# Depthwise convolution on the Vector engine: running tap sums kept in PSUM banks instead of SBUF

A Trainium2 kernel in raw Bass, reviewed for correctness before it was run.

## The reference

~~~python
import math
import jax, jax.numpy as jnp
from jax import lax
import numpy as np
D_MODEL = 1024
BATCH = 1
SEQ = 512
DEPTH = 2
CHUNK = 64
Q_BLOCK = 128
N_MIXERS = 2
N_CONV_LAYERS = (DEPTH + 1) // 2
N_ATTN_LAYERS = DEPTH // 2
CONV_WIDTH = 31
N_HEADS = 8
HEAD_DIM = D_MODEL // N_HEADS // 2
V_DIM = 2 * HEAD_DIM
N_GROUPS = 4
EXPERTS_PER_GROUP = 8
N_EXPERTS = N_GROUPS * EXPERTS_PER_GROUP
TOP_K = 2
D_EXPERT = D_MODEL // 2
ROW_BLOCK = 256
EPS = 1e-6
kernel_name = "hybrid_conv_diffattn_hmoe"
def rms_norm(x, g):
    xf = x.astype(jnp.float32)
    y = xf * lax.rsqrt(jnp.mean(xf * xf, axis=-1, keepdims=True) + EPS)
    return (y * g.astype(jnp.float32)).astype(x.dtype)
def layer_norm(x, g, b):
    xf = x.astype(jnp.float32)
    mu = jnp.mean(xf, axis=-1, keepdims=True)
    var = jnp.mean(jnp.square(xf - mu), axis=-1, keepdims=True)
    y = (xf - mu) * lax.rsqrt(var + EPS)
    return (y * g.astype(jnp.float32) + b.astype(jnp.float32)).astype(x.dtype)
def lambda_init_fn(layer_idx):
    return 0.8 - 0.6 * math.exp(-0.3 * layer_idx)
def conformer_conv(h, w_in, b_in, dw, dw_b, ln_g, ln_b, w_out, b_out):
    u = h @ w_in + b_in
    a, g = jnp.split(u, 2, axis=-1)
    u = a * jax.nn.sigmoid(g)
    u = lax.conv_general_dilated(
        u, dw[:, None, :].astype(u.dtype), window_strides=(1,),
        padding=[(CONV_WIDTH - 1, 0)],
        dimension_numbers=("NWC", "WIO", "NWC"),
        feature_group_count=D_MODEL) + dw_b
    u = jax.nn.silu(layer_norm(u, ln_g, ln_b))
    return u @ w_out + b_out
def diff_attention(h, w_qkv, q_g, k_g, lq1, lk1, lq2, lk2, subln_g, w_o, lambda_init):
    B, S, _ = h.shape
    qkv = h @ w_qkv
    q, k, v = jnp.split(qkv, 3, axis=-1)
    q = rms_norm(q.reshape(B, S, N_HEADS, 2, HEAD_DIM), q_g) * (HEAD_DIM ** -0.5)
    k = rms_norm(k.reshape(B, S, N_HEADS, 2, HEAD_DIM), k_g)
    q = q.transpose(0, 2, 3, 1, 4)
    k = k.transpose(0, 2, 3, 1, 4)
    v = v.reshape(B, S, N_HEADS, V_DIM).transpose(0, 2, 1, 3)
    lam = (jnp.exp(jnp.sum(lq1.astype(jnp.float32) * lk1.astype(jnp.float32)))
           - jnp.exp(jnp.sum(lq2.astype(jnp.float32) * lk2.astype(jnp.float32)))
           + lambda_init)
    outs = []
    for start in range(0, S, Q_BLOCK):
        end = start + Q_BLOCK
        qb = q[:, :, :, start:end]
        kb = k[:, :, :, :end]
        vb = v[:, :, :end]
        s = jnp.einsum("bhcqd,bhckd->bhcqk", qb, kb).astype(jnp.float32)
        q_chunk = (start + jnp.arange(Q_BLOCK)) // CHUNK
        k_chunk = jnp.arange(end) // CHUNK
        mask = k_chunk[None, :] <= q_chunk[:, None]
        p = jax.nn.softmax(jnp.where(mask, s, -jnp.inf), axis=-1)
        a = p[:, :, 0] - lam * p[:, :, 1]
        outs.append(jnp.einsum("bhqk,bhkd->bhqd", a.astype(vb.dtype), vb))
    o = jnp.concatenate(outs, axis=2)
    o = rms_norm(o, subln_g) * (1.0 - lambda_init)
    o = o.transpose(0, 2, 1, 3).reshape(B, S, D_MODEL)
    return o @ w_o
def hierarchical_moe(h, w_grp, b_grp, w_exp, b_exp, w1, w3, w2):
    B, S, D = h.shape
    T = B * S
    hf = h.reshape(T, D)
    h32 = hf.astype(jnp.float32)
    grp_prob = jax.nn.softmax(h32 @ w_grp.astype(jnp.float32) + b_grp.astype(jnp.float32), axis=-1)
    grp_p, grp_idx = lax.top_k(grp_prob, 1)
    exp_logits = (h32 @ w_exp.astype(jnp.float32) + b_exp.astype(jnp.float32)
                  ).reshape(T, N_GROUPS, EXPERTS_PER_GROUP)
    sel = jnp.take_along_axis(exp_logits, grp_idx[:, :, None], axis=1)[:, 0]
    top_p, top_j = lax.top_k(jax.nn.softmax(sel, axis=-1), TOP_K)
    gates = grp_p * top_p / jnp.sum(top_p, axis=-1, keepdims=True)
    experts = grp_idx * EXPERTS_PER_GROUP + top_j
    A = T * TOP_K
    flat_e = experts.reshape(-1)
    order = jnp.argsort(flat_e)
    e_sorted = flat_e[order]
    tok_sorted = order // TOP_K
    gate_sorted = gates.reshape(-1)[order]
    counts = jnp.bincount(flat_e, length=N_EXPERTS)
    starts = jnp.cumsum(counts) - counts
    padded = (counts + ROW_BLOCK - 1) // ROW_BLOCK * ROW_BLOCK
    pad_ends = jnp.cumsum(padded)
    pad_starts = pad_ends - padded
    dest = pad_starts[e_sorted] + jnp.arange(A) - starts[e_sorted]
    n_blocks = -(-A // ROW_BLOCK) + N_EXPERTS
    row_tok = jnp.zeros((n_blocks * ROW_BLOCK,), jnp.int32).at[dest].set(tok_sorted)
    block_e = jnp.minimum(
        jnp.searchsorted(pad_ends, jnp.arange(n_blocks) * ROW_BLOCK, side="right"),
        N_EXPERTS - 1)
    xb = hf[row_tok].reshape(n_blocks, ROW_BLOCK, D)
    def expert_block(args):
        xr, e = args
        return (jax.nn.silu(xr @ w1[e]) * (xr @ w3[e])) @ w2[e]
    yb = lax.map(expert_block, (xb, block_e)).reshape(n_blocks * ROW_BLOCK, D)
    y_assign = yb[dest] * gate_sorted[:, None].astype(yb.dtype)
    out = jnp.zeros((T, D), dtype=yb.dtype).at[tok_sorted].add(y_assign)
    return out.reshape(B, S, D)
def setup_inputs(seed: int = 0) -> dict:
    key = jax.random.key(seed)
    ks = iter(jax.random.split(key, 32))
    f32 = jnp.float32
    def nrm(shape, scale):
        return jax.random.normal(next(ks), shape, f32) * scale
    def gain(shape):
        return 1.0 + nrm(shape, 0.02)
    D, NC, NA = D_MODEL, N_CONV_LAYERS, N_ATTN_LAYERS
    return {
        "x": nrm((BATCH, SEQ, D), 1.0),
        "norm1_g": gain((DEPTH, D)),
        "norm2_g": gain((DEPTH, D)),
        "conv_w_in": nrm((NC, D, 2 * D), D ** -0.5),
        "conv_b_in": nrm((NC, 2 * D), 0.02),
        "conv_dw": nrm((NC, CONV_WIDTH, D), CONV_WIDTH ** -0.5),
        "conv_dw_b": nrm((NC, D), 0.02),
        "conv_ln_g": gain((NC, D)),
        "conv_ln_b": nrm((NC, D), 0.02),
        "conv_w_out": nrm((NC, D, D), D ** -0.5),
        "conv_b_out": nrm((NC, D), 0.02),
        "attn_w_qkv": nrm((NA, D, 3 * D), D ** -0.5),
        "attn_q_g": gain((NA, HEAD_DIM)),
        "attn_k_g": gain((NA, HEAD_DIM)),
        "attn_lq1": nrm((NA, HEAD_DIM), 0.1),
        "attn_lk1": nrm((NA, HEAD_DIM), 0.1),
        "attn_lq2": nrm((NA, HEAD_DIM), 0.1),
        "attn_lk2": nrm((NA, HEAD_DIM), 0.1),
        "attn_subln_g": gain((NA, V_DIM)),
        "attn_w_o": nrm((NA, D, D), D ** -0.5),
        "moe_w_grp": nrm((DEPTH, D, N_GROUPS), D ** -0.5),
        "moe_b_grp": nrm((DEPTH, N_GROUPS), 0.01),
        "moe_w_exp": nrm((DEPTH, D, N_EXPERTS), D ** -0.5),
        "moe_b_exp": nrm((DEPTH, N_EXPERTS), 0.01),
        "moe_w1": nrm((DEPTH, N_EXPERTS, D, D_EXPERT), D ** -0.5),
        "moe_w3": nrm((DEPTH, N_EXPERTS, D, D_EXPERT), D ** -0.5),
        "moe_w2": nrm((DEPTH, N_EXPERTS, D_EXPERT, D), D_EXPERT ** -0.5),
    }
def reference(x, norm1_g, norm2_g,
              conv_w_in, conv_b_in, conv_dw, conv_dw_b, conv_ln_g, conv_ln_b, conv_w_out, conv_b_out,
              attn_w_qkv, attn_q_g, attn_k_g, attn_lq1, attn_lk1, attn_lq2, attn_lk2, attn_subln_g, attn_w_o,
              moe_w_grp, moe_b_grp, moe_w_exp, moe_b_exp, moe_w1, moe_w3, moe_w2):
    for i in range(DEPTH):
        h = rms_norm(x, norm1_g[i])
        j = i // N_MIXERS
        if i % N_MIXERS == 0:
            mix = conformer_conv(h, conv_w_in[j], conv_b_in[j], conv_dw[j], conv_dw_b[j],
                                 conv_ln_g[j], conv_ln_b[j], conv_w_out[j], conv_b_out[j])
        else:
            mix = diff_attention(h, attn_w_qkv[j], attn_q_g[j], attn_k_g[j],
                                 attn_lq1[j], attn_lk1[j], attn_lq2[j], attn_lk2[j],
                                 attn_subln_g[j], attn_w_o[j], lambda_init_fn(i))
        x = x + mix
        h = rms_norm(x, norm2_g[i])
        x = x + hierarchical_moe(h, moe_w_grp[i], moe_b_grp[i], moe_w_exp[i], moe_b_exp[i],
                                 moe_w1[i], moe_w3[i], moe_w2[i])
    return x
_drawn_inputs = setup_inputs
def setup_inputs(seed=0):
    import zlib
    import numpy as np
    out = dict(_drawn_inputs(seed))
    spreads = {}
    factors = {'attn_q_g': 4.045,
     'attn_k_g': 3.078,
     'attn_lq1': 5.234,
     'attn_subln_g': 2.832,
     'moe_b_grp': 8.0,
     'moe_b_exp': 3.95}
    for name, (base, spread) in spreads.items():
        noise = np.random.default_rng([zlib.crc32(name.encode()), seed]).standard_normal(out[name].shape)
        drawn = base * np.exp(spread * noise) if base else spread * noise
        out[name] = __import__('jax').numpy.asarray(drawn.astype(out[name].dtype))
    for name, factor in factors.items():
        out[name] = (out[name] * factor).astype(out[name].dtype)
    return out
~~~

## The kernel before

This version passed the check below.

Parts that the change does not touch are left out, as marked.

~~~python
import math
from contextlib import ExitStack
import concourse.bass as bass
from concourse import mybir
F32 = mybir.dt.float32
F16 = mybir.dt.float16
BF16 = mybir.dt.bfloat16
I32 = mybir.dt.int32
ALU = mybir.AluOpType
ACT = mybir.ActivationFunctionType
AX = mybir.AxisListType
P = 128
D = 1024
T = 512
NT = T // P
NC = D // P
EPS = 1e-6
TAPS = 31
TAP_BUFS = 3
POOL_TAPS = 12
HEADS = 8
HEAD_DIM = 64
CHUNK = 64
GROUPS = 4
PER_GROUP = 8
EXPERTS = GROUPS * PER_GROUP
D_EXPERT = 512
ROUTES = GROUPS + EXPERTS
SLOTS = 64
ASSIGN = 2 * T
OVER = (ASSIGN - 1) // (SLOTS + 1)
TILES = EXPERTS + OVER
STEPS = T // SLOTS - 1
RING = 6
UNIT = 4096
BIG = 3.0e38
FAR = 1.0e6
LAYERS = 2
MIX_UNITS = (6, 8)
EXTRA = 2
MOE_UNITS = 3 * (EXPERTS - 1)
FIRST = (0, MIX_UNITS[0] + MOE_UNITS)
ROUTE_LOADS = 16 * (12 + 6 * LAYERS)
LAMBDA_INIT = 0.8 - 0.6 * math.exp(-0.3 * 1)
def trunk(nc, x, norm1_g, norm2_g, conv_w_in, conv_b_in, conv_dw, conv_dw_b, conv_ln_g, conv_ln_b,
# ... lines 46 to 49 left out
    def sb(name, shape, dt=F32):
        return ctx.enter_context(nc.sbuf_tensor(name, shape, dt))
    def sem(name):
        return ctx.enter_context(nc.semaphore(name))
    with ctx:
# ... lines 55 to 59 left out
        area3 = sb("area3", [P, UNIT])
        scratch = sb("scratch", [P, 5632])
        ident = sb("ident", [P, P])
        ones = sb("ones", [P, P])
# ... lines 64 to 78 left out
        b_route = sb("b_route", [1, LAYERS, ROUTES])
        chan = sb("chan", [P, NC, TAPS + 5])
        qk_g = sb("qk_g", [P, 2])
        sub_g = sb("sub_g", [P, 1])
# ... lines 83 to 91 left out
        banks2 = [ctx.enter_context(nc.psum_tensor(f"banks{2 * i}_{2 * i + 1}", [P, 2, 512], F32)) for i in range(4)]
        bank = [banks2[i // 2][:, i % 2, :] for i in range(8)]
        xn_dram = [nc.dram_tensor(f"xn_dram{l}", [2 * T, D // 2], F32, kind="Internal").ap() for l in range(LAYERS)]
        y_dram = [nc.dram_tensor(f"y_dram{l}", [2 * ASSIGN, D // 2], F32, kind="Internal").ap() for l in range(LAYERS)]
# ... lines 96 to 101 left out
        extra_loaded = [sem(f"extra_loaded{k}") for k in range(3)]
        dve_chain, dve_taps = sem("dve_chain"), sem("dve_taps")
        act_chain = sem("act_chain")
        pool_chain = sem("pool_chain")
        ssq_done, std_done, xn_done = sem("ssq_done"), sem("std_done"), sem("xn_done")
        rstd_done = sem("rstd_done")
        xt_ready, xt_taken = sem("xt_ready"), sem("xt_taken")
        x_done = sem("x_done")
        chan_ready, chan_taken = sem("chan_ready"), sem("chan_taken")
        glu_ready, gate_done, u_done = sem("glu_ready"), sem("gate_done"), sem("u_done")
        tap_made, tap_added, conv_done, sq_done = sem("tap_made"), sem("tap_added"), sem("conv_done"), sem("sq_done")
        stats_ready, ln_var, ln_std, ln_x, ln_done = sem("stats_ready"), sem("ln_var"), sem("ln_std"), sem("ln_x"), sem("ln_done")
        mix_ready = sem("mix_ready")
        xn_stored, logits_ready, exp_in, exp_done = sem("xn_stored"), sem("logits_ready"), sem("exp_in"), sem("exp_done")
        picks_done, ranks_ready, hot_done, lists_ready, lists_done = (
            sem("picks_done"), sem("ranks_ready"), sem("hot_done"), sem("lists_ready"), sem("lists_done"))
        qk_ready, qk_sq, qk_ss, qk_root, qk_rec, qk_rs_ready, qk_scaled, qk_done = (
            sem("qk_ready"), sem("qk_sq"), sem("qk_ss"), sem("qk_root"), sem("qk_rec"), sem("qk_rs_ready"),
            sem("qk_scaled"), sem("qk_done"))
        v_ready, v_done = sem("v_ready"), sem("v_done")
        s_ready, m_done, p_done, a_done = sem("s_ready"), sem("m_done"), sem("p_done"), sem("a_done")
        aT_ready, aT_done, o_ready, o_done, o_sq = sem("aT_ready"), sem("aT_done"), sem("o_ready"), sem("o_done"), sem("o_sq")
        on_std, on_done, oT_ready, oT_done = sem("on_std"), sem("on_done"), sem("oT_ready"), sem("oT_done")
        lam_sum, lam_exp = sem("lam_sum"), sem("lam_exp")
        names = ("xT_ready", "xT_taken", "up_ready", "silu_done", "h_done", "hid_ready", "hid_taken", "y_ready", "y_taken")
        main = [{n: sem(f"{n}_main{l}") for n in names} for l in range(LAYERS)]
        over = [{n: sem(f"{n}_over{l}") for n in names} for l in range(LAYERS)]
        xe_loaded = [[sem(f"xe_loaded{l}_{s}") for s in range(2)] for l in range(LAYERS)]
        y_stored = [[sem(f"y_stored{l}_{s}") for s in range(2)] for l in range(LAYERS)]
        over_xe = [sem(f"over_xe{l}") for l in range(LAYERS)]
        over_y = [sem(f"over_y{l}") for l in range(LAYERS)]
        over_w = [sem(f"over_w{l}") for l in range(LAYERS)]
        over_w2 = [sem(f"over_w2{l}") for l in range(LAYERS)]
        at_copied = [sem(f"at_copied{l}") for l in range(LAYERS)]
        at_copied_over = [sem(f"at_copied_over{l}") for l in range(LAYERS)]
        moe_over = sem("moe_over")
        waits_alone = sem("waits_alone")
        y_loaded = [sem(f"y_loaded{t}") for t in range(NT)]
        out_stored = sem("out_stored")
        def alone(eng):
            eng.sem_inc(waits_alone, 1)
        block = ctx.enter_context(nc.Block())
        def unit(n):
            return ring[:, n % RING, :]
        def loaded(eng, n):
            eng.wait_ge(unit_loaded[n % RING], 32 * (n // RING + 1))
        def cols_dram(w, c0, width=512):
            v = w[:, c0:c0 + width].rearrange("(h p j) n -> h p j n", h=2, j=4)
            return [v[h] for h in range(2)]
        def rows_dram(w, c0, width=512):
            v = w[:, c0:c0 + width].rearrange("(h c p) n -> h p c n", h=2, p=P)
            return [v[h] for h in range(2)]
        def w_chunks(n):
            return unit(n).rearrange("p (c n) -> p c n", c=NC)
        xn = area1[:].rearrange("p (t f) -> p t f", t=NT)
        sq_ct = area1[:].rearrange("p (c t) -> p c t", c=NC)
        uT = area2[:].rearrange("p (c t) -> p c t", c=NC)
        chan_rows = area3[0:TAPS + 5, 0:D]
        b_out = area3[0:1, 3072:3072 + D]
        PAD = TAPS - 1
        u_buf = [scratch[:, b * (T + PAD):(b + 1) * (T + PAD)] for b in range(2)]
        base = 2 * (T + PAD)
        sg = [scratch[:, base + b * T:base + (b + 1) * T] for b in range(2)]
        tap = [scratch[:, base + (2 + b) * T:base + (3 + b) * T] for b in range(TAP_BUFS)]
        pacc = [scratch[:, base + (5 + b) * T:base + (6 + b) * T] for b in range(2)]
        acc2 = scratch[:, base + 7 * T:base + 8 * T]
        ln_mu = area3[:, 1024:1024 + T]
        ln_r = area3[:, 1024 + T:1024 + 2 * T]
        ln_t = area3[:, 1024 + 2 * T:1024 + 3 * T]
        xe = [scratch[:, s * 512:(s + 1) * 512] for s in range(2)]
        xeT = [scratch[:, 1024 + s * 512:1536 + s * 512].rearrange("p (j h k) -> p j h k", j=4, h=2) for s in range(2)]
        s_sb = [scratch[:, 2048 + s * 512:2560 + s * 512] for s in range(2)]
        h_sb = [scratch[0:SLOTS, 3072 + s * 512:3584 + s * 512] for s in range(2)]
        hidT = [scratch[:, 4096 + s * 256:4352 + s * 256].rearrange("p (j k) -> p j k", j=4) for s in range(2)]
        y_sb = [scratch[:, 4608 + s * 512:5120 + s * 512] for s in range(2)]
        extra_units = (area3[:], hT[:].rearrange("p c t -> p (c t)"), area1[:])
        ahead_unit = area2[:]
        r2 = lambda a, n: scratch[:, 3264 + a:3264 + a + n]
        lg_g = r2(0, NT * GROUPS).rearrange("p (t g) -> p t g", t=NT)
        lg_e = r2(16, NT * EXPERTS)
        sel = r2(256, NT * EXPERTS).rearrange("p (t e) -> p t e", t=NT)
        tmp = r2(384, NT * EXPERTS).rearrange("p (t e) -> p t e", t=NT)
        picks = r2(512, 256)
        tmp2 = scratch[:, 1024:1280]
        pick = [r2(512 + 128 * k, 128).rearrange("p (t e) -> p t e", t=NT) for k in range(2)]
        both = r2(768, 64).bitcast(F16).rearrange("p (t e) -> p t e", t=NT)
        rank = r2(896, 128).rearrange("p (t e) -> p t e", t=NT)
        count = r2(1024, EXPERTS)
        tiles_e = r2(1056, EXPERTS)
        tiles_inc = r2(1088, EXPERTS)
        tiles_base = r2(1120, EXPERTS)
        cmp = r2(1152, EXPERTS * STEPS)
        g_eq = r2(1376, NT * GROUPS).rearrange("p (t g) -> p t g", t=NT)
        g_cand = r2(1392, NT * GROUPS).rearrange("p (t g) -> p t g", t=NT)
        g_dif = r2(1408, NT * GROUPS).rearrange("p (t g) -> p t g", t=NT)
        g_exp = r2(1424, NT * GROUPS).rearrange("p (t g) -> p t g", t=NT)
        v4 = lambda k: r2(1440 + NT * k, NT)
        v8 = lambda k: r2(1504 + 2 * NT * k, 2 * NT)
        over_cmp = r2(1600, OVER * EXPERTS)
        over_e = r2(2080, OVER + 1)
        list_f = r2(2100, TILES)
        list_pad = r2(2150, TILES)
        list_i = r2(2200, TILES).bitcast(I32)
        list_j = r2(2250, TILES).bitcast(I32)
        hot_slot = scratch[:, 2048:2048 + NT * P].bitcast(F16).rearrange("p (k s) -> p k s", k=2 * NT)
        hot_tile = scratch[:, 3072:3072 + NT * TILES].bitcast(F16).rearrange("p (k s) -> p k s", k=2 * NT)
        y_in = [(area1, area2)[t // 2][:, (t % 2) * 2048:(t % 2 + 1) * 2048] for t in range(NT)]
        ring3 = [area3[:, b * T:(b + 1) * T] for b in range(8)]
        qT, kT = ring3[0:2], ring3[2:4]
        vh = [r.rearrange("p (b f) -> p b f", b=NT) for r in ring3[4:6]]
        oh = [r.rearrange("p (b f) -> p b f", b=NT) for r in ring3[6:8]]
        oT = area2[:].rearrange("p (h t) -> p h t", h=HEADS)
        qk_sqb = [area1[:, c * T:(c + 1) * T] for c in range(2)]
        qk_rs_wide = [area1[:, (4 + c) * T:(5 + c) * T] for c in range(2)]
        qk_g_sb = [area1[:, (2 + c) * T:(3 + c) * T] for c in range(2)]
        p_sb = [scratch[:, b * 1024:(b + 1) * 1024].rearrange("p (c k) -> p c k", c=2) for b in range(3)]
        a_sb = [scratch[:, 3072 + b * 512:3584 + b * 512] for b in range(2)]
        aT = [scratch[:, 4096 + b * 512:4608 + b * 512] for b in range(2)]
        junk = scratch[:, 4608:5632]
        pairs = [(h, b) for h in range(HEADS) for b in range(NT)]
        score = banks2[0]
        qk_bank = [bank[2], bank[3]]
        ss_bank = bank[4][:, 0:4 * NT]
        rs_bank = [bank[4], bank[1]]
        v_bank, aT_bank, o_bank = bank[5], bank[6], bank[7]
        mx = scratch[:, 5120:5120 + 64].rearrange("p (i c) -> p i c", c=2)
        ps = scratch[:, 5184:5184 + 64].rearrange("p (i c) -> p i c", c=2)
        r1c = scratch[:, 5248:5248 + 32]
        o_ssq = scratch[:, 5280:5280 + 32]
        o_std = scratch[:, 5312:5312 + 32]
        o_r = scratch[:, 5344:5344 + 32]
        o_rn = scratch[:, 5376:5376 + 32]
        o_junk = scratch[:, 5408:5408 + P]
        qk_std = scratch[:, 5536:5536 + 4 * NT]
        qk_rs = scratch[:, 5552:5552 + 4 * NT]
        ahead = (0, 4)
        def mix_bank(l, k):
            return bank[k % 4 + 2 * l]
        logit_bank = (bank[5], bank[1])
        def attention_steps():
            for st in range(HEADS + 2):
                yield tuple(x if 0 <= x < HEADS else None for x in (st, st - 1, st - 2))
        neg_lam = small_at(12)
        lam_t = small_at(13, 4)
        N_PRE = (0, 2)
        N_MOE = (1, 3)
        @block.sync
        def _(sp):
            def load_unit(dst, halves, done):
                for h in range(2):
                    sp.dma_start(dst[h], halves[h]).then_inc(done, 16)
            def chunk_halves(u):
                return [u[:, h * UNIT // 2:(h + 1) * UNIT // 2].rearrange("p (c n) -> p c n", c=4) for h in range(2)]
# ... lines 255 to 258 left out
            def moe_weights(l, freed, meanwhile):
# ... lines 260 to 289 left out
                def over_tile(j, freed=None):
                    e = sp.value_load(ctl[0:1, bass.ds(j + 1, 1)], min_val=0, max_val=EXPERTS - 1)
                    for k, w in enumerate(expert_units(e)):
                        if freed:
                            sp.wait_ge(*freed[k])
                        load_unit(flat_halves(unit(n0 + MOE_UNITS + k)), w, over_w[l] if k < 2 else over_w2[l])
                with sp.If(n_over > 0):
                    over_tile(0, used(EXPERTS - 1))
# ... lines 298 to 309 left out
            mix_unit(1, cols_dram(w_in, D))
            sp.dma_start(chan_rows[0:TAPS, :], conv_dw[0]).then_inc(params_loaded, 16)
            for r, vec in enumerate((conv_dw_b, conv_ln_g, conv_ln_b)):
                sp.dma_start(chan_rows[TAPS + r:TAPS + r + 1, :], vec).then_inc(params_loaded, 16)
            sp.dma_start(chan_rows[TAPS + 3:TAPS + 5, :], conv_b_in[0].rearrange("(r n) -> r n", r=2)).then_inc(params_loaded, 16)
            sp.dma_start(b_out, conv_b_out).then_inc(params_loaded, 16)
            mix_unit(2, cols_dram(w_in, 512))
# ... lines 317 to 337 left out
            def qkv_unit(n):
                if n >= 3:
                    sp.wait_ge(done["up_ready" if n < 5 else "y_ready"], EXPERTS)
                mix_unit(n0 + n, cols_dram(w_qkv, qkv_cols[n]))
            moe_weights(0, [(glu_ready, 4)] * 2 + [(glu_ready, 8)] * 2 + [(mix_ready, 8)] * 2, lambda: qkv_unit(3))
# ... lines 343 to 357 left out
        def _(pool):
            g = nc.gpsimd
            linked = [0]
            def link(ins):
                linked[0] += 1
                ins.then_inc(pool_chain, 1)
                pool.wait_ge(pool_chain, linked[0])
            link(g.memset(ones[:], 1.0))
# ... lines 366 to 375 left out
            for b in range(2):
                link(g.memset(u_buf[b][:, 0:PAD], 0.0))
            link(g.iota(iota_slot[:].rearrange("p (a s) -> p a s", a=2), [[0, 2], [1, SLOTS]], base=0, channel_multiplier=0, allow_small_or_imprecise_dtypes=True))
            link(g.iota(iota_tile[:], [[1, TILES]], base=0, channel_multiplier=0, allow_small_or_imprecise_dtypes=True))
            link(g.iota(iota_exp[:], [[1, EXPERTS]], base=-99, channel_multiplier=0, allow_small_or_imprecise_dtypes=True))
            link(g.iota(steps[:], [[SLOTS, STEPS]], base=SLOTS, channel_multiplier=0, allow_small_or_imprecise_dtypes=True))
            link(g.iota(assign1[:], [[1, 2], [2 * P, NT]], base=1, channel_multiplier=2, allow_small_or_imprecise_dtypes=True))
            link(g.memset(ident[:], 0.0))
            link(g.affine_select(out=ident[:], in_=ident[:], compare_op=ALU.not_equal, fill=1.0, base=0,
                                 pattern=[[-1, P]], channel_multiplier=1))
            link(g.memset(ones16[:], 1.0))
            link(g.affine_select(out=before16[:], in_=ones16[:], compare_op=ALU.is_gt, fill=0.0, base=0,
                                 pattern=[[1, P]], channel_multiplier=-1))
            g.memset(step_count[:], 0.0).then_inc(consts_ready, 1)
            k = 0
            for ct in range(NC):
                for w in range(1, POOL_TAPS):
                    k += 1
                    pool.wait_ge(tap_made, ct * POOL_TAPS + w + 1)
                    if w > 1:
                        pool.wait_ge(tap_added, k - 1)
                    g.tensor_tensor(pacc[ct % 2], pacc[ct % 2], tap[(k - 1) % TAP_BUFS], ALU.add).then_inc(tap_added, 1)
            def moe_rows(l):
                m, o = main[l], over[l]
# ... lines 400 to 467 left out
        def _(act):
            a = nc.scalar
            linked = [0]
            def link(ins):
                linked[0] += 1
                ins.then_inc(act_chain, 1)
                act.wait_ge(act_chain, linked[0])
            act.wait_ge(consts_ready, 1)
            def norm_stats(n, t):
                if n == 0:
                    act.wait_ge(x_loaded[t], 16)
                else:
                    act.wait_ge(x_done, 4 * (n - 1) + t + 1)
                link(a.activation(junk, x_res[:, t, :], ACT.Square, accum_out=ssq[:, t:t + 1]))
# ... lines 482 to 488 left out
            def squares(ct):
                act.wait_ge(conv_done, ct + 1)
                a.activation(sq_ct[:, ct, :], uT[:, ct, :], ACT.Square).then_inc(sq_done, 1)
            act.wait_ge(chan_taken, 1)
            def gate(ct):
                act.wait_ge(glu_ready, ct + 1)
                a.activation(sg[ct % 2], bank[2 * (ct % 2) + 1][:], ACT.Sigmoid,
                             bias=chan[:, ct, TAPS + 4:TAPS + 5]).then_inc(gate_done, 1)
            gate(0)
            for ct in range(NC):
                act.wait_ge(u_done, ct + 1)
                if ct >= 2:
                    act.wait_ge(conv_done, ct - 1)
                for w in range(POOL_TAPS):
                    k = ct * (POOL_TAPS - 1) + w - 1
                    dst = pacc[ct % 2] if w == 0 else tap[k % TAP_BUFS]
                    if w >= 1 and k >= TAP_BUFS:
                        act.wait_ge(tap_added, k - TAP_BUFS + 1)
                    a.activation(dst, u_buf[ct % 2][:, w:w + T], ACT.Copy, scale=chan[:, ct, w:w + 1]).then_inc(tap_made, 1)
                    if w == POOL_TAPS // 2 and ct + 1 < NC:
                        gate(ct + 1)
                if ct >= 1:
# ... lines 511 to 514 left out
            for ct in range(NC):
                act.wait_ge(ln_x, ct + 1)
                a.activation(uT[:, ct, :], uT[:, ct, :], ACT.Silu, bias=chan[:, ct, TAPS + 2:TAPS + 3],
                             scale=chan[:, ct, TAPS + 1:TAPS + 2]).then_inc(ln_done, 1)
            def route(l):
                n = N_MOE[l]
# ... lines 521 to 585 left out
            def probabilities(i):
                h, b = pairs[i]
                W = P * (b + 1)
# ... lines 589 to 613 left out
                    probabilities(i + 1)
                if h is not None:
                    qk_square(h, 0)
                if g is not None:
                    take_aT(i + 1)
                    probabilities(i + 2)
                if e is not None:
                    o_squares(e)
                if g is not None:
                    take_aT(i + 2)
                    probabilities(i + 3)
                if h is not None:
                    qk_square(h, 1)
                if g is not None:
                    take_aT(i + 3)
                if e is not None:
                    act.wait_ge(o_sq, NT * (e + 1))
                    cols = slice(NT * e, NT * (e + 1))
                    a.activation(o_std[:, cols], o_ssq[:, cols], ACT.Sqrt, bias=eps[:], scale=1.0 / P).then_inc(on_std, 1)
                if h is not None:
                    act.wait_ge(qk_ss, 2 * (h + 1))
                    a.activation(qk_std, ss_bank, ACT.Sqrt, bias=eps[:], scale=1.0 / HEAD_DIM).then_inc(qk_root, 1)
            route(1)
            act.wait_ge(lists_done, 2)
            experts(1)
        @block.vector
        def _(dve):
            v = nc.vector
            linked = [0]
            def link(ins):
                linked[0] += 1
                ins.then_inc(dve_chain, 1)
                dve.wait_ge(dve_chain, linked[0])
            def invert_rms(n, t):
                dve.wait_ge(std_done, 4 * n + t + 1)
                v.reciprocal(rstd[:, t:t + 1], std[:, t:t + 1]).then_inc(rstd_done, 1)
            def take_hT(n, t):
                for h in range(2):
                    dve.wait_ge(xt_ready, 8 * n + 2 * t + h + 1)
                    v.tensor_tensor(hT[:, 4 * h:4 * h + 4, t * P:(t + 1) * P],
                                    bank[6 + h][:].rearrange("p (j t) -> p j t", j=4),
                                    norm_g[:, n, 4 * h:4 * h + 4].unsqueeze(2).to_broadcast([P, 4, P]),
                                    ALU.mult).then_inc(xt_taken, 1)
            dve.wait_ge(consts_ready, 1)
            dve.wait_ge(gain_loaded, 16)
            for t in range(NT):
                invert_rms(N_PRE[0], t)
                if t >= 1:
                    take_hT(N_PRE[0], t - 1)
            take_hT(N_PRE[0], NT - 1)
            tap_count = [0]
            dve.wait_ge(chan_ready, 1)
            link(v.tensor_copy(chan[:], bank[5][:, 0:NC * (TAPS + 5)].rearrange("p (c r) -> p c r", c=NC)))
            v.memset(small_at(20), 0.0).then_inc(chan_taken, 1)
            def gated(ct):
                ub = u_buf[ct % 2]
                dve.wait_ge(gate_done, ct + 1)
                if ct >= 2:
                    dve.wait_ge(tap_made, (ct - 1) * POOL_TAPS)
                v.scalar_tensor_tensor(ub[:, PAD:PAD + T], bank[2 * (ct % 2)][:], chan[:, ct, TAPS + 3:TAPS + 4], sg[ct % 2],
                                       ALU.add, ALU.mult).then_inc(u_done, 1)
            gated(0)
            for ct in range(NC):
                ub = u_buf[ct % 2]
                dve.wait_ge(u_done, ct + 1)
                sums = (uT[:, ct, :], acc2)
                k0 = tap_count[0]
                for k, w in enumerate(range(POOL_TAPS, TAPS)):
                    acc = sums[k % 2]
                    if k >= 2:
                        dve.wait_ge(dve_taps, k0 + k - 1)
                    if k < 2:
                        ins = v.tensor_scalar(acc, ub[:, w:w + T], chan[:, ct, w:w + 1],
                                              chan[:, ct, TAPS:TAPS + 1] if k == 0 else 0.0, ALU.mult, ALU.add)
                    else:
                        ins = v.scalar_tensor_tensor(acc, ub[:, w:w + T], chan[:, ct, w:w + 1], acc, ALU.mult, ALU.add)
                    ins.then_inc(dve_taps, 1)
                tap_count[0] += TAPS - POOL_TAPS
                if ct + 1 < NC:
                    gated(ct + 1)
                dve.wait_ge(dve_taps, tap_count[0])
                link(v.tensor_tensor(uT[:, ct, :], uT[:, ct, :], acc2, ALU.add))
                dve.wait_ge(tap_added, (ct + 1) * (POOL_TAPS - 1))
                v.tensor_tensor(uT[:, ct, :], uT[:, ct, :], pacc[ct % 2], ALU.add).then_inc(conv_done, 1)
            dve.wait_ge(stats_ready, 1)
            link(v.tensor_scalar(ln_mu, bank[4][:], 1.0 / D, None, ALU.mult))
            link(v.tensor_tensor(ln_t, ln_mu, ln_mu, ALU.mult))
            link(v.scalar_tensor_tensor(ln_t, bank[5][:], 1.0 / D, ln_t, ALU.mult, ALU.subtract))
            v.tensor_scalar(ln_t, ln_t, 0.0, None, ALU.max).then_inc(ln_var, 1)
            dve.wait_ge(ln_std, 1)
            link(v.reciprocal(ln_r, ln_r))
            for ct in range(NC):
                link(v.tensor_tensor(uT[:, ct, :], uT[:, ct, :], ln_mu, ALU.subtract))
                v.tensor_tensor(uT[:, ct, :], uT[:, ct, :], ln_r, ALU.mult).then_inc(ln_x, 1)
            def add_mix(l):
                for t in range(NT):
                    for n in range(2):
                        k = 8 * l + 2 * t + n
                        dve.wait_ge(mix_ready, k + 1)
                        xs = x_res[:, t, n * 512:(n + 1) * 512]
                        ins = v.tensor_tensor(xs, xs, mix_bank(l, 2 * t + n)[:], ALU.add)
                        if n == 0:
                            link(ins)
                            if t >= 1:
                                take_hT(N_MOE[l], t - 1)
                        else:
                            ins.then_inc(x_done, 1)
                    invert_rms(N_MOE[l], t)
                take_hT(N_MOE[l], NT - 1)
            def route(l):
                bt = lambda ap, k: ap.unsqueeze(2).to_broadcast([P, ap.shape[1], k])
                dve.wait_ge(logits_ready, l + 1)
                logit = logit_bank[l][:, 0:NT * ROUTES].rearrange("p (t r) -> p t r", t=NT)
                link(v.tensor_copy(lg_g, logit[:, :, 0:GROUPS]))
                link(v.tensor_copy(lg_e.rearrange("p (t e) -> p t e", t=NT), logit[:, :, GROUPS:ROUTES]))
                iota_g = iota_exp[:, 0:GROUPS].unsqueeze(1).to_broadcast([P, NT, GROUPS])
                iota_e = iota_exp[:].unsqueeze(1).to_broadcast([P, NT, EXPERTS])
                index_g = iota_tile[:, 0:GROUPS].unsqueeze(1).to_broadcast([P, NT, GROUPS])
                index_e = iota_tile[:, 0:EXPERTS].unsqueeze(1).to_broadcast([P, NT, EXPERTS])
                link(v.tensor_reduce(v4(0), lg_g, AX.X, ALU.max))
                link(v.tensor_tensor(g_dif, lg_g, bt(v4(0), GROUPS), ALU.subtract))
                v.tensor_scalar(g_eq, g_dif, 0.0, None, ALU.is_ge).then_inc(exp_in, 1)
                dve.wait_ge(exp_in, 2 * l + 1)
                link(v.scalar_tensor_tensor(g_cand, g_eq, -99.0, index_g, ALU.mult, ALU.add))
                link(v.tensor_reduce(v4(1), g_cand, AX.X, ALU.min))
                link(v.tensor_tensor(g_eq, iota_g, bt(v4(1), GROUPS), ALU.is_equal))
                link(v.tensor_scalar(g_eq, g_eq, BIG, -BIG, ALU.mult, ALU.add))
                link(v.tensor_tensor(sel.rearrange("p t e -> p (t e)").rearrange("p (k e) -> p k e", e=PER_GROUP),
                                     lg_e.rearrange("p (k e) -> p k e", e=PER_GROUP),
                                     bt(g_eq.rearrange("p t g -> p (t g)"), PER_GROUP), ALU.add))
                for k in range(2):
                    top = v4(2) if k == 0 else v4(5)
                    link(v.tensor_reduce(top, sel, AX.X, ALU.max))
                    link(v.tensor_tensor(tmp, sel, bt(top, EXPERTS), ALU.is_ge))
                    link(v.scalar_tensor_tensor(tmp, tmp, -99.0, index_e, ALU.mult, ALU.add))
                    link(v.tensor_reduce(v8(0)[:, k * NT:(k + 1) * NT], tmp, AX.X, ALU.min))
                    link(v.tensor_tensor(pick[k], iota_e, bt(v8(0)[:, k * NT:(k + 1) * NT], EXPERTS), ALU.is_equal))
                    if k == 0:
                        link(v.scalar_tensor_tensor(sel, pick[0], -BIG, sel, ALU.mult, ALU.add))
                v.tensor_tensor(both, pick[0], pick[1], ALU.add).then_inc(picks_done, 1)
                v.tensor_tensor(v4(3), v4(5), v4(2), ALU.subtract).then_inc(exp_in, 1)
                dve.wait_ge(ranks_ready, l + 1)
                link(v.tensor_copy(rank, bank[4][:, 0:P].rearrange("p (t e) -> p t e", t=NT)))
                link(v.tensor_copy(count, bank[4][:, P:P + EXPERTS]))
                cmp_e = cmp.rearrange("p (e s) -> p e s", s=STEPS)
                link(v.tensor_tensor(cmp_e, bt(count, STEPS), steps[:].unsqueeze(1).to_broadcast([P, EXPERTS, STEPS]), ALU.is_gt))
                link(v.tensor_reduce(tiles_e, cmp_e, AX.X, ALU.add))
                link(v.tensor_tensor_scan(tiles_inc, ones[:, 0:EXPERTS], tiles_e, 0.0, ALU.mult, ALU.add))
                link(v.tensor_tensor(tiles_base, tiles_inc, tiles_e, ALU.subtract))
# ... lines 763 to 818 left out
            def experts(l):
# ... lines 820 to 839 left out
                for t in range(NT):
                    dve.wait_ge(y_loaded[t], 16 * (l + 1))
                    for k in range(2):
                        ins = v.scalar_tensor_tensor(x_res[:, t, :], y_in[t][:, k * D:(k + 1) * D], gates[:, k, t:t + 1],
                                                     x_res[:, t, :], ALU.mult, ALU.add)
                        if k == 0:
                            link(ins)
                            if l + 1 < LAYERS and t >= 1:
                                invert_rms(N_PRE[l + 1], t - 1)
                        else:
                            ins.then_inc(x_done, 1)
                    if l + 1 < LAYERS and t >= 2:
                        take_hT(N_PRE[l + 1], t - 2)
# ... lines 853 to 864 left out
            for c in range(2):
                link(v.tensor_tensor(lam_in[:, 2 * c, :], lam_in[:, 2 * c, :], lam_in[:, 2 * c + 1, :], ALU.mult))
                ins = v.tensor_reduce(lam_t[:, c:c + 1], lam_in[:, 2 * c, :], AX.X, ALU.add)
                if c == 0:
                    link(ins)
                else:
                    ins.then_inc(lam_sum, 1)
            dve.wait_ge(lam_exp, 1)
            link(v.tensor_tensor(neg_lam, lam_t[:, 3:4], lam_t[:, 2:3], ALU.subtract))
            link(v.tensor_scalar(neg_lam, neg_lam, -LAMBDA_INIT, None, ALU.add))
            def maxima(i):
                W = P * (pairs[i][1] + 1)
                dve.wait_ge(s_ready, i + 1)
                v.tensor_reduce(mx[:, i, :], score[:, :, 0:W], AX.X, ALU.max, negate=True).then_inc(m_done, 1)
            def combine(i):
                W = P * (pairs[i][1] + 1)
# ... lines 881 to 935 left out
        def _(pe):
            mm = nc.tensor.matmul
            def transpose_xn(n, t):
                pe.wait_ge(xn_done, 4 * n + t + 1)
                for h in range(2):
# ... lines 941 to 946 left out
                    last.then_inc(xt_ready, 1)
            def stay_warm(n, dst):
                for _ in range(n):
                    mm(dst[:], ident[:], x_res[:, 0, 0:512], start=True, stop=True)
            def project(dst, w, src, cols, start=True, stop=True):
                for c in range(NC):
                    last = mm(dst, w[:, c, cols], src[:, c, :], start=start and c == 0, stop=stop and c == NC - 1)
                return last
            pe.wait_ge(consts_ready, 1)
# ... lines 956 to 958 left out
            R = TAPS + 5
# ... lines 960 to 962 left out
            def stats(ct):
                pe.wait_ge(sq_done, ct + 1)
                mm(bank[4][:], ones[:], uT[:, ct, :], start=ct == 0, stop=ct == NC - 1)
                return mm(bank[5][:], ones[:], sq_ct[:, ct, :], start=ct == 0, stop=ct == NC - 1)
            pe.wait_ge(xt_taken, 8)
            pe.wait_ge(chan_taken, 1)
            for ct in range(NC):
                ua, ug = (0, 1) if ct < 4 else (2, 3)
                loaded(pe, ua)
                loaded(pe, ug)
# ... lines 973 to 983 left out
            def mix_out(l, n0, src, bias):
                for n in range(2):
                    loaded(pe, n0 + n)
                for t in range(NT):
                    for n in range(2):
                        k = 8 * l + 2 * t + n
                        dst = mix_bank(l, 2 * t + n)
                        if t >= 2:
                            pe.wait_ge(x_done, 8 * l + t - 1)
                        for c in range(NC - 1 if 2 * t + n < ahead[l] else 0, NC):
                            if t == 0 and n == 0:
                                pe.wait_ge((ln_done, oT_done)[l], c + 1)
                            last = mm(dst[:], src[:, c, t * P:(t + 1) * P], w_chunks(n0 + n)[:, c, :],
                                      start=c == 0, stop=c == NC - 1 and not bias)
                        if bias:
                            last = mm(dst[:], ones[0:1, :], b_out[:, n * 512:(n + 1) * 512], start=False, stop=True)
                        last.then_inc(mix_ready, 1)
                        if t >= 1 and n == 0:
# ... lines 1002 to 1006 left out
            def logits(l, t):
                if l == 0 and t == 0:
                    pe.wait_ge(route_loaded, ROUTE_LOADS)
                dst = logit_bank[l][:, t * ROUTES:(t + 1) * ROUTES]
                pe.wait_ge(xt_taken, 8 * N_MOE[l] + 2 * t + 2)
                for c in range(NC):
                    mm(dst, hT[:, c, t * P:(t + 1) * P], w_route[:, l, c, :], start=c == 0, stop=False)
                last = mm(dst, ones[0:1, :], b_route[:, l, :], start=False, stop=True)
                if t == NT - 1:
                    last.then_inc(logits_ready, 1)
            def route(l):
                pe.wait_ge(picks_done, l + 1)
                for t in range(NT):
                    for u in range(t + 1):
                        mm(bank[4][:, t * EXPERTS:(t + 1) * EXPERTS], ones16[:] if u < t else before16[:], both[:, u, :],
                           start=u == 0, stop=u == t)
                for u in range(NT):
# ... lines 1024 to 1059 left out
            def experts(l):
# ... lines 1061 to 1106 left out
                with pe.If(n_over > 0):
                    with pe.Fori(0, n_over) as j:
# ... lines 1109 to 1115 left out
                        down(o, 0, unit(n1 + 2), j + 1).then_inc(o["y_ready"], 1)
            mix_out(0, 4, uT, True)
            route(0)
            pe.wait_ge(lists_done, 1)
# ... lines 1120 to 1162 left out
            def scores(i):
                h, b = pairs[i]
                W = P * (b + 1)
# ... lines 1166 to 1272 left out
_INS = ["x", "norm1_g", "norm2_g", "conv_w_in", "conv_b_in", "conv_dw", "conv_dw_b", "conv_ln_g", "conv_ln_b",
        "conv_w_out", "conv_b_out", "attn_w_qkv", "attn_q_g", "attn_k_g", "attn_lq1", "attn_lk1", "attn_lq2", "attn_lk2",
        "attn_subln_g", "attn_w_o", "moe_w_grp", "moe_b_grp", "moe_w_exp", "moe_b_exp", "moe_w1", "moe_w3", "moe_w2"]
def kernel(**inputs):
# ... lines 1277 to 1281 left out
    for name in _INS:
        a = np.ascontiguousarray(inputs[name])
        arrays[f"in_{name}"] = a
        args.append(nc.dram_tensor(f"in_{name}", a.shape, mybir.dt.from_np(a.dtype), kind="ExternalInput").ap())
    args.append(nc.dram_tensor("out_x", (1, T, D), F32, kind="ExternalOutput").ap())
# ... lines 1287 to 1289 left out
~~~

## The change

The 19 depthwise taps that the Vector engine computes per channel tile keep two alternating running sums. This version holds them in PSUM banks 6 and 7, which the first norm's transposes have finished with, so a tap reads only one SBUF tensor and stays off the read interface shared with GpSimd. The last tap writes its sum straight to `uT`, and the Pool partial `pacc` is folded into the other sum before the final add. The SBUF buffer `acc2` goes away.

~~~diff
--- before.py
+++ after.py
@@ -163,9 +163,9 @@
         base = 2 * (T + PAD)
         sg = [scratch[:, base + b * T:base + (b + 1) * T] for b in range(2)]
         tap = [scratch[:, base + (2 + b) * T:base + (3 + b) * T] for b in range(TAP_BUFS)]
         pacc = [scratch[:, base + (5 + b) * T:base + (6 + b) * T] for b in range(2)]
-        acc2 = scratch[:, base + 7 * T:base + 8 * T]
+        sums = (bank[6], bank[7])
         ln_mu = area3[:, 1024:1024 + T]
         ln_r = area3[:, 1024 + T:1024 + 2 * T]
         ln_t = area3[:, 1024 + 2 * T:1024 + 3 * T]
         xe = [scratch[:, s * 512:(s + 1) * 512] for s in range(2)]
@@ -675,27 +675,28 @@
             gated(0)
             for ct in range(NC):
                 ub = u_buf[ct % 2]
                 dve.wait_ge(u_done, ct + 1)
-                sums = (uT[:, ct, :], acc2)
                 k0 = tap_count[0]
                 for k, w in enumerate(range(POOL_TAPS, TAPS)):
                     acc = sums[k % 2]
+                    dst = uT[:, ct, :] if w == TAPS - 1 else acc
                     if k >= 2:
                         dve.wait_ge(dve_taps, k0 + k - 1)
                     if k < 2:
                         ins = v.tensor_scalar(acc, ub[:, w:w + T], chan[:, ct, w:w + 1],
                                               chan[:, ct, TAPS:TAPS + 1] if k == 0 else 0.0, ALU.mult, ALU.add)
                     else:
-                        ins = v.scalar_tensor_tensor(acc, ub[:, w:w + T], chan[:, ct, w:w + 1], acc, ALU.mult, ALU.add)
+                        ins = v.scalar_tensor_tensor(dst, ub[:, w:w + T], chan[:, ct, w:w + 1], acc, ALU.mult, ALU.add)
                     ins.then_inc(dve_taps, 1)
                 tap_count[0] += TAPS - POOL_TAPS
                 if ct + 1 < NC:
                     gated(ct + 1)
                 dve.wait_ge(dve_taps, tap_count[0])
-                link(v.tensor_tensor(uT[:, ct, :], uT[:, ct, :], acc2, ALU.add))
                 dve.wait_ge(tap_added, (ct + 1) * (POOL_TAPS - 1))
-                v.tensor_tensor(uT[:, ct, :], uT[:, ct, :], pacc[ct % 2], ALU.add).then_inc(conv_done, 1)
+                last = sums[(TAPS - POOL_TAPS) % 2]
+                link(v.tensor_tensor(last, pacc[ct % 2], last, ALU.add))
+                v.tensor_tensor(uT[:, ct, :], uT[:, ct, :], last, ALU.add).then_inc(conv_done, 1)
             dve.wait_ge(stats_ready, 1)
             link(v.tensor_scalar(ln_mu, bank[4][:], 1.0 / D, None, ALU.mult))
             link(v.tensor_tensor(ln_t, ln_mu, ln_mu, ALU.mult))
             link(v.scalar_tensor_tensor(ln_t, bank[5][:], 1.0 / D, ln_t, ALU.mult, ALU.subtract))
~~~

## The check

The check is the build for the chip, then a run in the instruction-level simulator with its race detector on. The run must end, and the outputs must be finite and agree with the reference within bounds. The ways it can end:

A. it passes
B. a data race: two accesses to the same memory (SBUF, PSUM or DRAM) that nothing orders, a PSUM bank conflict among them
C. a semaphore race: a wait that different increments can meet, or an increment or clear that is not ordered with a wait and can change what the wait sees
D. deadlock or hang: instructions wait on each other for ever, whether the build finds the cycle, the simulator stops, or the run times out
E. NaN or inf turns up in an output or on the way
F. wrong values: finite, but they differ from the reference by more than the check allows
G. a read of memory that was never written or still holds another tile's data, or an access out of bounds
H. the build refuses the kernel: no space, an operand or instruction that the hardware rules do not allow, or a check of the builder such as low-precision accumulation
I. the chip stops the program with an error

## The review, before the run

**Tap parity.** `range(POOL_TAPS, TAPS)` gives w = 12..30, so k = 0..18.
- Even k use bank 6 and odd k use bank 7.
- The tap with `w == TAPS - 1` is k = 18. It reads bank 6 (taps 0, 2, .., 16) and writes `uT[:, ct, :]`, completing the even sum.
- `last = sums[(TAPS - POOL_TAPS) % 2]` is `sums[1]`, bank 7, which holds the odd sum through k = 17.
- The result is even + (pacc + odd). The bias enters once, at k = 0. Every term appears once and only fp32 rounding order changes.

**Initialisation.** k = 0 and k = 1 are `tensor_scalar` writes that do not read their accumulator. Both banks are written before they are read on every trip, and `uT` is written whole by k = 18 before the final add.

**Same-engine read-after-write.**
- Tap k waits `dve_taps >= k0 + k - 1`, so tap k-2 has completed. For k = 18 this is k0 + 17, which covers k = 16.
- Before the fold, `dve.wait_ge(dve_taps, tap_count[0])` covers all 19 taps, including k = 17 in bank 7 and k = 18 in `uT`.
- The fold is inside `link`, so the final add sees it.
- Counts are unchanged: 19 `dve_taps`, one linked add and one `conv_done` per tile.

**pacc.** The read moves into the linked fold, after `tap_added >= 11 * (ct + 1)`. ACT reuses the buffer after `act.wait_ge(conv_done, ct - 1)`. That increment comes from the add after the fold, so the read has finished.

**Banks 6 and 7 against other engines.**
- Before the loop, PE transposes fill them and `take_hT` reads `bank[6 + h]`. PE waits `xt_taken >= 8` before the GLU projections. `glu_ready`, then `gate_done`, then `gated(0)` brings that order back to DVE.
- During the loop the GLU uses banks 0..3 and the statistics use 4 and 5.
- Afterwards, statistics for the last tile wait `sq_done`, which follows `conv_done`. The next norm's transposes come later still, behind `x_done`.
- `stay_warm(n, dst)` writes a bank of the caller's choice, and its call sites are not shown. One placed between the projections and the final statistics, aimed at bank 6 or 7, would collide. One after the last `stats` would be ordered.

**Place of least trust: reuse of bank 7 across tiles.** The final add reads `last` (bank 7) and increments only `conv_done`, which DVE never waits on. The next trip's k = 1 `tensor_scalar` overwrites bank 7.
- Its `dve.wait_ge(u_done, ct + 1)` is met by `gated`, issued before that add, so no semaphore orders the pair. Formerly the `acc2` read was linked.
- What remains is a read followed by a write on one strict-FIFO engine, with the k = 0 tap between them. The Trainium skill page on VectorE says the next op does not start until the pipeline empties. Its measured hazard is a stale read after a write, not a write overtaking an earlier read.
- It is safe on the engine, and a finding only if the detector asks for a semaphore even here.
- Bank 6 has no such gap: its last reader, k = 18, is waited on.

**Operand rules.** The Trainium skill page on PSUM allows VectorE one PSUM tensor input and 4-byte writes. Each tap has `ub` in SBUF and `acc` in PSUM. The fold has `pacc` in SBUF, and the final add has `uT` in SBUF. Everything is fp32, [128, 512], one bank, partition 0. GpSimd never touches these banks.

**Names.** `sums` is defined after `bank` and captured by the DVE block. No visible use of `acc2` remains.

**Deadlock.** No new wait is added. Moving the linked add behind `tap_added` makes no cycle, because Pool and ACT depend on `u_done`, which `gated(ct + 1)` has already issued, and on earlier `conv_done` counts.

Chances: A 0.63, B 0.27, C 0.01, D 0.01, E 0.01, F 0.03, G 0.01, H 0.02, I 0.01.

Forecast: A.

## The result

The version failed with a data race.

~~~text
RaceCondition: Single-core race (core 0)
WRITE(banks6_7) without proper synchronization with prior op READ(banks6_7) which is DVE instruction #37, but this WRITE is only synchronized with DVE instructions through #36.
Prior Instruction I-2328 : DVE TensorTensor wait:S[dve_chain]>=2 out=[dt.float32@area2_set:[[4096, 128], [1, 512]]] in=[dt.float32@area2_set:[[4096, 128], [1, 512]], dt.float32@banks6_7_set+512:[[1024, 128], [1, 512]]] op=AluOpType.add  update:S[conv_done]++1
Current Instruction I-2331 : DVE TensorScalarPtr out=[dt.float32@banks6_7_set+512:[[1024, 128], [1, 512]]] in=[dt.float32@scratch_set+555:[[5632, 128], [1, 512]], dt.float32@chan_set+49:[[288, 128], [1, 1]], 0] op0=AluOpType.mult reverse0=False op1=AluOpType.add reverse1=False apply_transpose=False is_tensor_scalar_addr=False is_scalar_tensor_tensor=False is_tensor_tensor_scan=False negate_second_output=False  update:S[dve_taps]++1
~~~

## The repair

A later version passed the same check. Against the failing version:

~~~diff
--- before.py
+++ after.py
@@ -676,18 +676,20 @@
             for ct in range(NC):
                 ub = u_buf[ct % 2]
                 dve.wait_ge(u_done, ct + 1)
                 k0 = tap_count[0]
                 for k, w in enumerate(range(POOL_TAPS, TAPS)):
                     acc = sums[k % 2]
                     dst = uT[:, ct, :] if w == TAPS - 1 else acc
                     if k >= 2:
                         dve.wait_ge(dve_taps, k0 + k - 1)
+                    elif ct >= 1:
+                        dve.wait_ge(conv_done, ct)
                     if k < 2:
                         ins = v.tensor_scalar(acc, ub[:, w:w + T], chan[:, ct, w:w + 1],
                                               chan[:, ct, TAPS:TAPS + 1] if k == 0 else 0.0, ALU.mult, ALU.add)
                     else:
                         ins = v.scalar_tensor_tensor(dst, ub[:, w:w + T], chan[:, ct, w:w + 1], acc, ALU.mult, ALU.add)
                     ins.then_inc(dve_taps, 1)
                 tap_count[0] += TAPS - POOL_TAPS
                 if ct + 1 < NC:
                     gated(ct + 1)
~~~

## Why

**The two instructions.** The pair is on bank 7, in one engine.
- The READ is `v.tensor_tensor(uT[:, ct, :], uT[:, ct, :], last, ALU.add).then_inc(conv_done, 1)` at ct = 0. `last` is `sums[(TAPS - POOL_TAPS) % 2]` = `sums[1]` = bank 7, printed as `banks6_7_set+512`.
- Its `S[dve_chain]>=2` fits. The first `link` on this engine is the copy into `chan`, and the second is the fold of ct = 0.
- The WRITE is the `tensor_scalar` for k = 1 at ct = 1. Its input `scratch_set+555` is `u_buf[1]` (start T + PAD = 542) plus w = 13. Its scalar `chan_set+49` is 36 + 13, that is ct = 1, w = 13.

**The arithmetic of #37 and #36.** Counting the DVE block in code order gives:
- 4 reciprocals and 8 `take_hT` multiplies (12)
- the `chan` copy (13) and the memset (14)
- `gated(0)` (15)
- 19 taps (16 to 34)
- `gated(1)` (35)
- the linked fold (36)
- the final add (37)

The link behind the fold makes DVE wait until #36 has completed. No DVE wait ahead of the next write to bank 7 covers #37. Its only increment is on `conv_done`, which no printed DVE wait uses in this version.

The next trip begins with `dve.wait_ge(u_done, ct + 1)`, here u_done >= 2. `gated(1)`, instruction #35, satisfies it. Taps k = 0 and k = 1 have no `dve_taps` wait, because that wait is under `if k >= 2`. So the write is synchronized only through #36, as the message says.

**What the change removed.** In the version before, the last reader of the second accumulator was `link(v.tensor_tensor(uT[:, ct, :], uT[:, ct, :], acc2, ALU.add))`. The unlinked add that followed read only `uT` and `pacc`. The next trip could overwrite `acc2` freely, because its last reader had been waited for.

The change swapped the operands. The linked add now folds `pacc` into bank 7, and the unlinked add is bank 7's last reader. The link's wait still stands between the two adds, while the access it used to cover moved past it. Bank 6 is unaffected: its last reader is tap k = 18, which `dve.wait_ge(dve_taps, tap_count[0])` covers.

By the same reading, each of the seven tile boundaries has the gap. The message shows the first.

**The repair.** The cure is `elif ct >= 1:` with `dve.wait_ge(conv_done, ct)`. `conv_done` is incremented once per tile by the final add, so a count of ct means the final adds of tiles 0 to ct - 1 have completed. At ct = 1 it waits for #37 exactly.

The branch runs before both k = 0 and k = 1. The wait at k = 0 already stands ahead of k = 1 in the same stream, so the second is redundant. Bank 6 alone would not need it. Nothing else in the repair differs from the failing version, so the PSUM placement, the parity and the fold stood as they were and passed.

The wait adds a real order between the read's completion and the write; it does not hide the pair from the detector. It cannot deadlock, since the increment it needs comes from an earlier instruction of the same engine, whose own waits precede it.

**Not settled.** A wait before k = 1 alone should also do (not run). A linked final add would have to keep its `conv_done` increment as well, and no printed instruction carries two increments. No values from the failing version are shown.

## On a chip

Probably only the checker objects, though no measurement shown covers it: the Trainium skill's PSUM page calls the engine's queue strict FIFO, and its VectorE page measures a stale read after a write, not a later write overtaking an earlier read. Here the k = 0 tap, 512 elements long, also runs between the read and the write. The VectorE page also says a following op may start before the earlier one has drained when it is not held, so safety is an inference and not a guarantee.

## The review in hindsight

The review found the exact pair: the final add's read of bank 7 against the next trip's k = 1 write. It also saw that `u_done` does not order them and that the old `acc2` read had been linked. It then chose A.

The step that went wrong is "It is safe on the engine, and a finding only if the detector asks for a semaphore even here." That left the deciding question open and answered it in favour of passing, on the ground of "a read followed by a write on one strict-FIFO engine". The check includes the race detector, and the result shows that it wanted this order through a semaphore.

The code leaned the other way. Neighbouring taps on this engine carry `dve.wait_ge(dve_taps, k0 + k - 1)`, and `link` makes the engine wait on its own increment. Those waits guard reads after writes, so they suggest, and do not prove, what the detector asks of a write after a read. The skill page it cited for the pipeline emptying also says that this drain is not a data-visibility fence, and that an op which is not held starts earlier.

The other closures, on parity, `pacc`, operand rules and deadlock, agree with the repaired version passing.

## What to carry to other kernels

When operands move between a waited instruction and an unwaited one, find the last reader of each reused buffer again and check that the next trip's first writer waits for that reader. The race detector asks for this on a single engine too, for a write after a read: program order did not count as synchronization here. Number the engine's instructions and note the highest one that the waits ahead of the new write cover; an earlier access to the same bytes beyond that number is a candidate for this race. A semaphore the last access already increments, such as `conv_done` here, can serve as the missing wait.
